# A change to a kernel

A Trainium2 kernel in raw Bass. Each change is traced through the code before it is run; then its result is given, and at the end why.

## The inputs

From the reference program:

~~~python
D_MODEL = 1024
BATCH = 1
SEQ = 512
DEPTH = 2
DEC_BATCH = 8
DEC_SEQ = 1
PAST_LEN = 1024
PAGE_SIZE = 128
N_PAGES = PAST_LEN // PAGE_SIZE
RG_WIDTH = D_MODEL
RG_BLOCKS = 8
RG_BLOCK_W = RG_WIDTH // RG_BLOCKS
RG_CONV_W = 4
RG_C = 8.0
GLA_HEADS = 4
GLA_DK = D_MODEL // (2 * GLA_HEADS)
GLA_DV = D_MODEL // GLA_HEADS
GLA_RANK = 16
GLA_TAU = 16.0
GLA_CHUNK = 64
NSA_HEADS = 16
NSA_KV_HEADS = 4
NSA_HPG = NSA_HEADS // NSA_KV_HEADS
NSA_DH = D_MODEL // NSA_HEADS
CMP_BLOCK = 32
CMP_STRIDE = 16
CMP_RATIO = CMP_BLOCK // CMP_STRIDE
SEL_BLOCK = 64
TOP_N = 16
WINDOW = 512
NSA_Q_BLOCK = 64
D_FF = ((8 * D_MODEL + 3 * 256 - 1) // (3 * 256)) * 256
KV_W = 2 * NSA_KV_HEADS * NSA_DH
IN_SIZES = (RG_WIDTH, RG_WIDTH,
            GLA_HEADS * GLA_DK, GLA_HEADS * GLA_DK, GLA_HEADS * GLA_DV, GLA_HEADS * GLA_DV, GLA_RANK,
            NSA_HEADS * NSA_DH, KV_W, KV_W, KV_W, 3 * NSA_HEADS,
            3 * D_MODEL)
D_IN = sum(IN_SIZES)
EPS = 1e-6
NEG = -1e30
~~~

The reference program's inputs, by name, type and shape:

~~~text
x_prompt: float32 [1, 512, 1024]
x_sample: float32 [8, 1, 1024]
cache_cmp_kv: float32 [2, 80, 128, 2, 4, 64]
cache_slc_kv: float32 [2, 80, 128, 2, 4, 64]
cache_win_kv: float32 [2, 8, 512, 2, 4, 64]
state_gla: float32 [2, 8, 4, 128, 256]
state_rglru: float32 [2, 8, 1024]
state_conv: float32 [2, 8, 3, 1024]
page_table: int32 [8, 8]
norm_mix_g: float32 [2, 1024]
w_in: float32 [2, 1024, 10816]
rg_conv_w: float32 [2, 4, 1024]
rg_conv_b: float32 [2, 1024]
rg_w_a: float32 [2, 8, 128, 128]
rg_b_a: float32 [2, 1024]
rg_w_x: float32 [2, 8, 128, 128]
rg_b_x: float32 [2, 1024]
rg_lambda: float32 [2, 1024]
gla_w_a: float32 [2, 16, 512]
gla_b_a: float32 [2, 512]
gla_norm_g: float32 [2, 256]
nsa_q_norm_g: float32 [2, 64]
nsa_k_norm_g: float32 [2, 3, 64]
nsa_phi_k: float32 [2, 32, 64, 64]
nsa_phi_v: float32 [2, 32, 64, 64]
nsa_cmp_pe: float32 [2, 2, 32, 64]
w_rg_out: float32 [2, 1024, 1024]
w_gla_out: float32 [2, 1024, 1024]
w_nsa_out: float32 [2, 1024, 1024]
w_out: float32 [2, 1024, 1024]
norm_ffn_g: float32 [2, 1024]
w_ffn_gate: float32 [2, 1024, 2816]
w_ffn_up: float32 [2, 1024, 2816]
w_ffn_down: float32 [2, 2816, 1024]
~~~

## The kernel

This version passes the check below. Parts that the changes do not touch are left out, as marked.

~~~python
import numpy as np
import concourse.bass as bass
from concourse import mybir
F32 = mybir.dt.float32
U8 = mybir.dt.uint8
I32 = mybir.dt.int32
U32 = mybir.dt.uint32
ALU = mybir.AluOpType
ACT = mybir.ActivationFunctionType
AX = mybir.AxisListType
P = 128
DM, T, NB, L = 1024, 512, 8, 2
TA = T + NB
KT = DM // P
NT = T // P
# ... lines 16 to 34 left out
PR = {"mix": 0, "ffn": 8, "cw": 16, "cb": 48, "ba": 56, "bx": 64, "lam": 72, "gba": 80, "gno": 84, "qn": 86, "kn": 87}
# ... lines 36 to 86 left out
        self.eng, self.sem, self.count = eng, sem, count
# ... lines 88 to 91 left out
    def wait(self, n=None):
# ... lines 93 to 96 left out
def slabs_of_layer():
# ... lines 98 to 119 left out
    for br, t in enumerate(("w_rg_out", "w_gla_out", "w_nsa_out")):
        for hf in range(2):
            add(f"mg{hf}{br}", "w_in", 0, KT, IN["merge"] + br * DM + 512 * hf, 512)
            add(f"mo{hf}{br}", t, 0, KT, 512 * hf, 512)
    for hf in range(2):
        add(f"wo{hf}", "w_out", 0, KT, 512 * hf, 512)
    marks.append(len(s))
    for c in range((FT + 3) // 4):
        w = min(512, FF - 512 * c)
        add(f"fg{c}", "w_ffn_gate", 0, KT, 512 * c, w)
        add(f"fu{c}", "w_ffn_up", 0, KT, 512 * c, w)
    for hf in range(2):
        for r in range(0, FT, 8):
            add(f"fd{hf}{r}", "w_ffn_down", r, min(8, FT - r), 512 * hf, 512)
    marks.append(len(s))
    return s, marks
def tiles_of_layer():
# ... lines 137 to 139 left out
    t += [(("gv", i, tt), "act") for i in range(2) for tt in range(NT + 1)]
    t += [(("gr", i), "act") for i in range(KT)]
    t += [(("gate", tt), "act") for tt in range(NT + 1)]
    t += [(("cmp", tt), "act") for tt in range(NT + 1)]
    t += [(("nq", i), "dve") for i in range(KT)]
    t += [((n, tt), "dve") for n in ("slc", "win") for tt in range(NT + 1)]
    for br in range(3):
# ... lines 147 to 153 stand in the diff
    return t
NSLOT = 3
def build(nc, A, O, C):
    sems = {}
    def sem(name):
        if name not in sems:
            sems[name] = nc.alloc_semaphore(name)
        return sems[name]
# ... lines 162 to 165 left out
    xT, hT, oaT, obT, ocT = (sb(n, [P, KT, TA]) for n in ("xT", "hT", "oaT", "obT", "ocT"))
# ... lines 167 to 176 left out
    rstd = sb("rstd", [P, 2, 8])
    ARENA = 15728
    arena = sb("arena", [P, ARENA])
    pair = [nc.alloc_psum_tensor(f"pair{i}", [P, 2, 512], F32) for i in range(4)]
    bank = [pair[i // 2][:, i % 2, :] for i in range(8)]
    gate_rows = nc.dram_tensor("gate_rows", [NB, 3 * NH], F32, kind="Internal").ap()
    cmp_rows = nc.dram_tensor("cmp_rows", [2, P, 2 * NB * NCS], F32, kind="Internal").ap()
    HA = TA // 2
    def both(i):
        return pair[i][:, :, 0:HA]
    def two(ap):
        return ap.rearrange("p (a b) -> p a b", a=2)
# ... lines 189 to 192 left out
    class Space:
        def __init__(self, flat):
            self.flat, self.at, self.end = flat, 0, flat.shape[1]
        def take(self, *dims):
            n = int(np.prod(dims))
            assert self.at + n <= self.end, (self.at, n, self.end)
            v = self.flat[:, self.at:self.at + n]
            self.at += n
            if len(dims) == 2:
                v = v.rearrange("p (a b) -> p a b", a=dims[0])
            if len(dims) == 3:
                v = v.rearrange("p (a b c) -> p a b c", a=dims[0], b=dims[1])
            if len(dims) == 4:
                v = v.rearrange("p (a b c d) -> p a b c d", a=dims[0], b=dims[1], c=dims[2])
            return v
    def flat(t):
        return t[:, :, :].rearrange("p a b -> p (a b)")
# ... lines 210 to 214 left out
    def pieces(name):
        return 4 if name.startswith("mo") and name.endswith("2") else 2 * KT if name.startswith("nq") else 1
    def slab_view(name):
        _, _, rt, _, w = SLABS[name]
        i = names.index(name)
        return ring[:, i % NSLOT, 0:rt * w].rearrange("p (k n) -> p k n", k=rt)
    def slab_ready(name):
        i = names.index(name)
        return sem(f"slab_in{i % NSLOT}"), 16 * sum(pieces(n) for n in names[i % NSLOT:i + 1:NSLOT])
    def slab_used(name):
        n, d = name.rstrip("0123456789"), name[len(name.rstrip("0123456789")):]
        if n in ("mg", "mo"):
            key = (n, int(d[0]), int(d[1]), 1)
        elif n == "gv":
            key = (n, int(d), NT)
        elif n in ("gate", "slc", "win", "cmp"):
# ... lines 231 to 236 stand in the diff
            key = (n, min(2 * int(d) + 1, FT // 2 - 1))
        else:
            key = (n, min(4 * int(d or 0) + 3, FT - 1))
        return sem("proj_done"), TI[key] + 1
    def load_slab(eng, name, l):
        t, r0, rt, c0, w = SLABS[name]
        i = names.index(name)
# ... lines 244 to 266 left out
    def proj_pair(key):
        return key[1] % 4 if key[0] == "fd" else TI[key] % 2
    def wait_proj_bank(pe, key):
        i = TI[key] - 2
        if key[0] == "fd":
            i = TI[("fd", 0)] - 1 if key[1] < 4 else TI[key] - 4
        if i < 0:
            return
        for e in ("act", "dve"):
            if key[0] == "fd" or TILES[i][1] == e:
                pe.wait_ge(sem(f"proj_read_{e}"), sum(1 for _, x in TILES[:i + 1] if x == e))
    def wait_proj(eng, key):
        eng.wait_ge(sem("proj_done"), TI[key] + 1)
    def proj_T(pe, key, lhs, rhs, nk=KT, m=P, made=None):
        wait_proj_bank(pe, key)
        o = proj_pair(key)
        for half in range(2):
            for k in range(nk):
                if made and half == 0:
                    pe.wait_ge(sem(made), k + 1)
                last = pe.matmul(pair[o][0:m, half, 0:HA], lhs(k), rhs[:, k, half * HA:(half + 1) * HA],
                                 start=(k == 0), stop=(k == nk - 1))
        last.then_inc(sem("proj_done"), 1)
    def proj_rows(pe, key, tt, slab, w):
        wait_proj_bank(pe, key)
        big = pair[proj_pair(key)][:, 0, :]
# ... lines 293 to 299 left out
                last = pe.matmul(big[0:rows, 0:w], hT[:, k, tt * P:tt * P + rows], slab[:, k, 0:w],
                                 start=(k == 0), stop=(k == KT - 1))
        last.then_inc(sem("proj_done"), 1)
    def quarters(key, tt, dst):
        big = pair[proj_pair(key)][:, 0, :]
        if tt < NT:
# ... lines 306 to 326 stand in the diff
    def nth_product(q, prod):
        return 7 * q + ORDER.index(prod)
    def step_bank(q, prod):
# ... lines 330 to 339 stand in the diff
        m, j, kh = int(name[1]) - 1, int(name[2]) - 1, half_tiles(q)
        col = 2 * P * (STEPS[q][-1] % 2) + m * P
        return slab_view(step_slab(q))[:, kh * j:kh * j + kh, col:col + P]
    def input_block(x, name):
        j, n, kh = int(name[1]) - 1, int(name[2]) - 1, x.shape[1] // 2
        return x[:, kh * j:kh * j + kh, n * HA:(n + 1) * HA]
    def wait_product(eng, q, prod):
        if prod == "P4":
            wait_proj(eng, STEPS[q])
        else:
            eng.wait_ge(sem("st_product"), 6 * q + ORDER.index(prod) + 1)
    def product(pe, q, prod, wsum, inputs, made=None):
        n, a, b = nth_product(q, prod), LEFT[prod], RIGHT[prod]
        x, xsum = inputs[set_of(q)]
        if n >= 8:
            q0, prod0 = (n - 8) // 7, ORDER[(n - 8) % 7]
            if prod0 == "P1":
                pe.wait_ge(sem("st_kept"), q0 + 1)
            else:
                pe.wait_ge(*sums_done(q0, LAST_READ[prod0]))
        if a[0] == "S":
            pe.wait_ge(sem("st_weights"), 4 * q + MADE_W[a])
            a = wsum(q, a)
# ... lines 363 to 369 stand in the diff
        kh = half_tiles(q)
        for k in range(kh):
            if made:
                pe.wait_ge(*normed(made, "h", k + 1))
            last = pe.matmul(step_bank(q, prod), a[:, k, :], b[:, k, :], start=(k == 0), stop=(k == kh - 1))
        last.then_inc(sem("proj_done" if prod == "P4" else "st_product"), 1)
    def weight_sums(dve, q, wsum):
        s_, v = slab_ready(step_slab(q))
        dve.wait_ge(s_, v)
        if q >= 2:
            wait_product(dve, q - 2, "P7")
        done = sem("st_weights")
        dve.tensor_tensor(wsum(q, "S1"), weight_block(q, "A21"), weight_block(q, "A22"), ALU.add).then_inc(done, 1)
        dve.tensor_tensor(wsum(q, "S3"), weight_block(q, "A11"), weight_block(q, "A21"), ALU.subtract).then_inc(done, 1)
        dve.wait_ge(done, 4 * q + MADE_W["S1"])
# ... lines 385 to 393 stand in the diff
        dve.wait_ge(done, n + MADE_X["T1"])
# ... lines 395 to 400 stand in the diff
    def quarters_of(t):
        return {"11": t[:, 0, 0:HA], "12": t[:, 0, HA:TA], "21": t[:, 1, 0:HA], "22": t[:, 1, HA:TA]}
    def add_product(dve, q, name, dst, a, prod, op=ALU.add, made=None):
        wait_product(dve, q, prod)
        if made:
            dve.wait_ge(*sums_done(q, made))
        dve.tensor_tensor(dst, a, step_bank(q, prod), op).then_inc(sem("st_sums"), 1)
    def stored_sums(dve, q, t):
        c_ = quarters_of(t)
        dve.wait_ge(sem("st_kept"), q + 1)
        add_product(dve, q, "U2", c_["21"], c_["11"], "P6")
        add_product(dve, q, "C11", c_["11"], c_["11"], "P2")
        add_product(dve, q, "U5", c_["22"], c_["21"], "P5", made="U2")
# ... lines 414 to 416 left out
        add_product(dve, q, "C21", c_["21"], c_["21"], "P4", ALU.subtract, made="U3")
        dve.wait_ge(*sums_done(q, "C21"))
    def added_sums(dve, q, t, u1, u2, u5):
        c_, done = quarters_of(t), sem("st_sums")
        dve.wait_ge(sem("st_kept"), q + 1)
        dve.tensor_tensor(c_["11"], c_["11"], u1, ALU.add).then_inc(done, 1)
        add_product(dve, q, "U2", u2, u1, "P6")
        add_product(dve, q, "C11", c_["11"], c_["11"], "P2", made="X11")
        add_product(dve, q, "U5", u5, u2, "P5", made="U2")
        add_product(dve, q, "C12", c_["12"], c_["12"], "P3", made="U5")
        dve.wait_ge(*sums_done(q, "C12"))
        dve.tensor_tensor(c_["12"], c_["12"], u5, ALU.add).then_inc(done, 1)
        add_product(dve, q, "C22", c_["22"], c_["22"], "P7")
        add_product(dve, q, "U3", u2, u2, "P7")
        dve.wait_ge(*sums_done(q, "C22"))
        dve.tensor_tensor(c_["22"], c_["22"], u5, ALU.add).then_inc(done, 1)
        dve.wait_ge(*sums_done(q, "U3"))
        dve.tensor_tensor(c_["21"], c_["21"], u2, ALU.add).then_inc(done, 1)
        add_product(dve, q, "C21", c_["21"], c_["21"], "P4", ALU.subtract, made="X21")
    def keep_first(act, q, dst):
        wait_product(act, q, "P1")
        act.activation(dst, step_bank(q, "P1"), ACT.Copy).then_inc(sem("st_kept"), 1)
    def open_slab(pe, name):
        s, v = slab_ready(name)
        pe.wait_ge(s, v)
        return slab_view(name)
    def bc(ap, n):
        return ap.unsqueeze(len(ap.shape)).to_broadcast(list(ap.shape) + [n])
    def rep(ap, n):
        return ap.unsqueeze(1).to_broadcast([ap.shape[0], n, ap.shape[1]])
    xr = arena[:, 0:5 * DM].rearrange("p (t n) -> p t n", t=5)
    lmask_in = arena[:, 5 * DM:6 * DM].bitcast(I32)
    pg_in = arena[:, 6 * DM:6 * DM + NB // 2 + NB * NPG].bitcast(I32)
    page_rows = NB // 2
    with nc.Block() as block:
        @block.sync
        def _(sp):
# ... lines 454 to 456 left out
            for ct in range(NB // 2):
                for b2 in range(2):
                    src = A["page_table"][2 * ct + b2].unsqueeze(1).to_broadcast([NPG, 8]).unsqueeze(2)
                    sp.dma_start(pg_in[b2 * 64:b2 * 64 + 64, ct:ct + 1], src,
                                 allow_slow_non_contiguous=True).then_inc(sem("pages_in"), 16)
            sp.dma_start(pg_in[:, NB // 2:], A["page_table"].rearrange("(a b) t -> a (b t)", a=1)
                         .to_broadcast([P, NB * NPG])).then_inc(sem("pages_in"), 16)
# ... lines 464 to 475 left out
        @block.vector
        def _(dve):
            for k in range(KT):
                dve.wait_ge(sem("io_turned"), k + 1)
                dve.tensor_copy(xT[:, k, 0:T], bank[k % 4][:, :])
                dve.tensor_copy(xT[:, k, T:TA], bank[4 + k % 4][:, 0:NB]).then_inc(sem("io_copied"), 1)
# ... lines 482 to 487 stand in the diff
    def norm_pe(pe, tag, ms):
        pe.wait_ge(*normed(tag, "sum", KT - 1))
        for tt, n in TOKENS:
            last = pe.matmul(bank[6][0:n, tt:tt + 1], ms[:, tt * P:tt * P + n], ones[:, 0:1], start=True, stop=True)
        last.then_inc(sem("norm_sum"), 1)
# ... lines 493 to 499 stand in the diff
        if k >= 2:
            act.wait_ge(*normed(tag, "sum", max(k - 2, 1)))
        act.activation(tag_sq[tag][k % 2], xT[:, k, :], ACT.Square).then_inc(sem("norm_sq"), 1)
    def add_square(dve, tag, k, ms):
        dve.wait_ge(*normed(tag, "sq", k + 1))
        if k >= 2:
            dve.wait_ge(*normed(tag, "sum", k - 1))
        dve.tensor_tensor(ms, tag_sq[tag][0] if k == 1 else ms, tag_sq[tag][k % 2], ALU.add
                          ).then_inc(sem("norm_sum"), 1)
# ... lines 509 to 511 left out
    def norm_root(act, tag):
        act.wait_ge(*normed(tag, "ms", 1))
        for ap in token_columns(rstd[:, 0, :]):
# ... lines 515 to 518 left out
    def norm_mean(dve, own, tag):
        dve.wait_ge(*normed(tag, "sum", KT))
        m, b = token_columns(rstd[:, 0, :]), token_columns(bank[6])
        own.tick(dve.tensor_scalar(m[0], b[0], 1.0 / DM, EPS, ALU.mult, ALU.add))
        own.wait()
        dve.tensor_scalar(m[1], b[1], 1.0 / DM, EPS, ALU.mult, ALU.add).then_inc(sem("norm_ms"), 1)
    def norm_dve(dve, own, tag, gain):
        dve.wait_ge(*normed(tag, "rt", 2))
        m, r = token_columns(rstd[:, 0, :]), token_columns(rstd[:, 1, :])
# ... lines 528 to 534 stand in the diff
    tag_sq = {}
    OCF, OBF = flat(ocT), flat(obT)
    with nc.Fori(0, L) as l:
        for cnt in own_counts.values():
            cnt[0] = 0
        sp0 = Space(arena[:, :])
        prow = sp0.take(P)
# ... lines 542 to 550 left out
        tag_sq["mix"] = [sp0.take(TA) for _ in range(2)]
# ... lines 552 to 554 left out
        AC, VB = ocT, obT
# ... lines 556 to 562 left out
        with nc.Block() as block:
            @block.sync
            def _(sp):
# ... lines 566 to 569 left out
                rows(PR["mix"], as_rows(A["norm_mix_g"][l]))
                rows(PR["ffn"], as_rows(A["norm_ffn_g"][l]))
# ... lines 572 to 585 left out
                for r in range(2):
                    sp.dma_start(kgain[:, r, :], A["nsa_k_norm_g"][l][r + 1].unsqueeze(0).to_broadcast([P, DH])
# ... lines 588 to 596 left out
            def _(pe):
                norm_pe(pe, "mix", ms0)
# ... lines 599 to 604 left out
                spread_roots_pe(pe, "mix")
                def gates(n):
# ... lines 607 to 612 left out
                    for j in range(2):
                        for half in range(2):
                            last = pe.matmul(pair[2 + j][:, half, 0:HA], gw[:, j, n, :],
                                             XC[n % 2][:, half * HA:(half + 1) * HA], start=True, stop=True)
                    last.then_inc(sem("rg_gate"), 1)
                for nm in ("rgx", "rgy"):
                    for i in range(2):
                        w = open_slab(pe, f"{nm}{i}")
                        for m in range(4):
                            n = 4 * i + m
                            proj_T(pe, (nm, n), lambda k: w[:, k, m * P:(m + 1) * P], hT,
# ... lines 624 to 628 left out
                ga, gk = open_slab(pe, "ga"), open_slab(pe, "gk")
                proj_T(pe, ("ga", 0), lambda k: ga[:, k, :], hT, m=RANK)
# ... lines 631 to 634 left out
                proj_T(pe, ("gk", 0), lambda k: gk[:, k, 0:P], hT)
            @block.scalar
            def _(act):
# ... lines 638 to 640 left out
                for k in range(KT):
                    square_tile(act, "mix", k)
                norm_root(act, "mix")
# ... lines 644 to 647 left out
                def evac_x(n):
# ... lines 649 to 651 left out
                    act.activation(two(XP[n % 2][:, 3:3 + TA]), both(proj_pair(("rgx", n))),
                                   ACT.Copy).then_inc(sem("proj_read_act"), 1)
                def gate_tanh(n):
# ... lines 655 to 658 left out
                    for j, (dst, b) in enumerate(((TR, 4), (TX, 5))):
                        act.activation(two(dst[n % 2]), both(2 + j), ACT.Tanh, scale=0.5,
# ... lines 661 to 671 left out
                def gelu(n):
                    wait_proj(act, ("rgy", n))
                    act.activation(two(oaT[:, n, :]), both(proj_pair(("rgy", n))),
# ... lines 675 to 688 left out
            def _(dve):
                own = Own(dve, sem("dve_own"), own_counts["dve"])
                for k in range(1, KT):
                    add_square(dve, "mix", k, ms0)
                norm_mean(dve, own, "mix")
# ... lines 694 to 698 left out
                norm_dve(dve, own, "mix", "mix")
                dve.wait_ge(sem("sp_ln"), 1)
                own(dve.tensor_scalar(pk[:, 3, :], pk[:, 1, :], 1.0, 1.0, ALU.add, ALU.subtract))
# ... lines 702 to 746 left out
                for n in range(KT):
# ... lines 748 to 755 left out
                    dve.tensor_tensor(oaT[:, n, :], oaT[:, n, :], XC[1], ALU.mult).then_inc(sem("rg_states"), 1)
                    dve.wait_ge(sem("rg_states"), n + 1)
        sp1 = Space(arena[:, :])
# ... lines 759 to 761 left out
        keep1 = sp1.at
# ... lines 763 to 771 left out
        oc1 = Space(OCF)
        NZ = oc1.take(GH * TA)
        oc1.at = 0
# ... lines 775 to 786 left out
        with nc.Block() as block:
# ... lines 788 to 798 left out
            def _(pe):
                w = open_slab(pe, "gk")
                for m in range(1, 4):
                    proj_T(pe, ("gk", m), lambda k: w[:, k, m * P:(m + 1) * P], hT)
                pe.wait_ge(sem("proj_read_act"), 2 * KT + 1)
                pe.wait_ge(sem("kc_in"), 16)
                for h in range(GH):
                    if h >= 2:
                        pe.wait_ge(sem("gl_z"), h - 1)
                    for half in range(2):
                        last = pe.matmul(pair[2 + h % 2][:, half, 0:HA], gwa[0:RANK, h * DK:(h + 1) * DK],
                                         GA[0:RANK, half * HA:(half + 1) * HA], start=True, stop=True)
                    last.then_inc(sem("gl_zp"), 1)
                w = open_slab(pe, "gq")
                for m in range(4):
                    proj_T(pe, ("gq", m), lambda k: w[:, k, m * P:(m + 1) * P], hT)
                for i in range(2):
                    w = open_slab(pe, f"gv{i}")
# ... lines 817 to 820 left out
                def gate_steps(m):
                    key = ("gr", m)
                    if m % 4 == 0:
                        gr[0] = open_slab(pe, f"gr{m // 4}")
# ... lines 825 to 827 left out
                    for half in range(2):
                        for k in range(KT):
                            last = pe.matmul(pair[proj_pair(key)][:, half, 0:HA], gr[0][:, k, m % 4 * P:(m % 4 + 1) * P],
                                             hT[:, k, half * HA:(half + 1) * HA], start=(k == 0), stop=(k == KT - 1))
# ... lines 832 to 834 left out
                def scores(h, i):
# ... lines 836 to 843 left out
                    for c_ in range(NT):
                        cs = slice(c_ * P, (c_ + 1) * P)
                        last = pe.matmul(bank[4 + v % 2][:, cs], kk[:, cs], qq[:, cs], start=True, stop=True)
                    last.then_inc(sem("gl_a"), 1)
                def turn_keys(h):
                    pe.wait_ge(sem("gl_kk"), h + 1)
                    for c_ in range(NT):
                        cs = slice(c_ * P, (c_ + 1) * P)
# ... lines 852 to 861 left out
                def outputs(h):
# ... lines 863 to 865 left out
                    for vh in range(2):
                        for c_ in range(NT):
                            cs = slice(c_ * P, (c_ + 1) * P)
# ... lines 869 to 883 left out
                def spread_roots(h):
                    pe.wait_ge(sem("gl_oms"), 2 * h + 2)
                    for c_ in range(NT):
                        last = pe.matmul(bank[7][:, c_ * P:(c_ + 1) * P],
                                         RS[:, 1, c_:c_ + 1].to_broadcast([P, P]), ident, start=True, stop=True)
# ... lines 889 to 912 left out
            def _(act):
                own = Own(act, sem("act_own"), own_counts["act"])
                def evac(key, dst, fn=ACT.Copy, scale=1.0):
                    wait_proj(act, key)
                    act.activation(two(dst), both(proj_pair(key)), fn, scale=scale).then_inc(sem("proj_read_act"), 1)
                wait_proj(act, ("ga", 0))
                act.activation(two(GA[0:RANK, :]), both(proj_pair(("ga", 0)))[0:RANK], ACT.Copy
# ... lines 920 to 941 left out
                def output_gate(m):
                    evac(("gr", m), obT[:, m, :])
# ... lines 944 to 958 left out
                def root_and_gate(h):
# ... lines 960 to 962 left out
                    o = obT[:, 2 * h:2 * h + 2, :]
# ... lines 964 to 987 left out
            def _(dve):
# ... lines 989 to 991 left out
                for ct in range(NB // 2):
                    own(dve.scalar_tensor_tensor(gather[:, 4 * ct:4 * ct + 4], pg_rows[:, ct:ct + 1].to_broadcast([P, 4]),
# ... lines 994 to 1000 left out
                for h in range(GH):
                    dve.wait_ge(sem("gl_zp"), h + 1)
                    dve.tensor_scalar(two(GB[:, h, :]), both(2 + h % 2), par[:, PR["gba"] + h:PR["gba"] + h + 1],
# ... lines 1004 to 1007 left out
                own(dve.scalar_tensor_tensor(GB, GB, 0.0, nz, ALU.min, ALU.subtract))
# ... lines 1009 to 1020 left out
                def diff(h, i):
                    u, half = h * NLV + i, LEVELS[i]
                    b, d = halves(GB[:, h, 0:T], half), halves(W[u % 2], half)
                    mid = b[:, :, 0, half - 1:half].to_broadcast([P, T // (2 * half), half])
                    own.tick(dve.tensor_tensor(d[:, :, 1, :], b[:, :, 1, :], mid, ALU.subtract))
                    dve.tensor_tensor(d[:, :, 0, :], mid, b[:, :, 0, :], ALU.subtract).then_inc(sem("gl_d"), 1)
# ... lines 1027 to 1045 left out
                def decay_logs(h):
                    b = chunks(GB[:, h, 0:T])
                    dve.tensor_tensor(chunks(KK), b[:, :, P - 1:P].to_broadcast([P, NT, P]), b,
                                      ALU.subtract).then_inc(sem("gl_ek"), 1)
# ... lines 1050 to 1122 left out
        sp2.at = keep1
# ... lines 1124 to 1251 left out
        P1 = [sp3.take(512) for _ in range(2)]
# ... lines 1253 to 1495 left out
        sp4.at = keep3
# ... lines 1497 to 1510 left out
        with nc.Block() as block:
# ... lines 1512 to 1515 left out
            def _(pe):
# ... lines 1517 to 1527 left out
                def sums(q):
# ... lines 1529 to 1555 left out
            def _(act):
                own = Own(act, sem("act_own"), own_counts["act"])
                def square(q):
                    act.wait_ge(sem("proj_read_dve"), sum(1 for k, e in TILES[:TI[chain[q]] + 1] if e == "dve"))
# ... lines 1560 to 1601 left out
            def _(dve):
                own = Own(dve, sem("dve_own"), own_counts["dve"])
                own(dve.tensor_scalar(qg, c("qsl"), par[:, PR["qn"]:PR["qn"] + 1], DH ** -0.5, ALU.mult, ALU.mult))
                def evac(q):
                    wait_proj(dve, chain[q])
                    src = pair[proj_pair(chain[q])]
                    if q >= KT:
# ... lines 1609 to 1615 left out
                        last.then_inc(sem("proj_read_dve"), 1)
                    else:
                        dve.tensor_copy(two(NQ[:, chain[q][1], :]), src[:, :, 0:HA]).then_inc(sem("proj_read_dve"), 1)
# ... lines 1619 to 1655 left out
        sp5.at = keep4
# ... lines 1657 to 1669 left out
        def before(size, g):
# ... lines 1671 to 1688 left out
        with nc.Block() as block:
# ... lines 1690 to 1695 left out
            def _(pe):
                def scores(g):
                    i, gp, br, pp = groups[g]
                    n = (i + 1) * P
                    for u in range(n_units(groups[g])):
                        a = u % 2
                        rows = slice(a * DH, (a + 1) * DH)
                        if g:
                            pe.wait_ge(sem("sa_read"), before(n_units, g - 1) + min(u + 1, n_units(groups[g - 1])))
# ... lines 1705 to 1713 left out
                def turn(g, half):
                    i, gp, br, pp = groups[g]
                    packed = n_turns(groups[g]) == 1
                    for a in range(2):
# ... lines 1718 to 1729 left out
                        pe.wait_ge(sem("sa_p"), before(n_soft, g) + u + 1)
                        at = half * (i + 1) if packed else 0
# ... lines 1732 to 1736 left out
                def values(g):
# ... lines 1738 to 1740 left out
                    for name in ("sa_pt_act", "sa_pt_dve"):
                        pe.wait_ge(sem(name), before(n_turns, g + 1))
# ... lines 1743 to 1772 left out
            def _(act):
                def exps(g, u):
                    s, st = SC[:, g % NSL], stat[:, g % NSL]
                    n = (groups[g][0] + 1) * P
                    act.wait_ge(sem("sa_read"), before(n_units, g) + u + 1)
                    act.activation(s[:, u, 0:n], s[:, u, 0:n], ACT.Exp, bias=st[:, u:u + 1], scale=-1.0,
                                   accum_out=st[:, 4 + u:5 + u]).then_inc(sem("sa_e"), 1)
                def comp_exps(g):
                    s = SC[:, g % NSL, 0, 0:2 * P]
                    act.wait_ge(sem("sa_read"), before(n_units, g + 1))
                    act.activation(s, s, ACT.Exp, scale=-1.0).then_inc(sem("sa_e"), 1)
                def copy(g, half):
# ... lines 1785 to 1787 left out
                    act.wait_ge(sem("sa_t_act"), before(n_turns, g) + half + 1)
# ... lines 1789 to 1811 left out
            def _(dve):
                own = Own(dve, sem("dve_own"), own_counts["dve"])
                nsl, dist, dcmp, mcmp = c("nsl"), c("dist"), c("dcmp"), c("mcmp")
                def slot_free(g):
                    if g >= NSL:
                        for name in ("sa_t_act", "sa_t_dve"):
                            dve.wait_ge(sem(name), before(n_turns, g - NSL + 1))
                def biased(g, u):
# ... lines 1820 to 1822 left out
                    dve.wait_ge(sem("sa_s"), before(n_units, g) + u + 1)
# ... lines 1824 to 1829 left out
                def comp_biased(g):
# ... lines 1831 to 1833 left out
                    dve.wait_ge(sem("sa_s"), before(n_units, g) + 2)
                    d = dcmp[:, i * NCP:(i + 1) * NCP].unsqueeze(1).unsqueeze(1).to_broadcast([P, 2, HPG, NCP])
                    dve.tensor_tensor(s.rearrange("p (a h n) -> p a h n", a=2, h=HPG),
                                      pair[0][:, :, 0:P].rearrange("p a (h n) -> p a h n", h=HPG), d, ALU.add
                                      ).then_inc(sem("sa_read"), 1)
                    dve.wait_ge(sem("sa_read"), before(n_units, g) + 1)
                    own(dve.tensor_tensor(heads8(s), heads8(s), bc(nsl[:, 8 * gp:8 * gp + 8], NCP), ALU.mult))
                    own(dve.reduce_max(st[:, 0:8], heads8(s), AX.X))
                    dve.tensor_tensor(heads8(s), bc(st[:, 0:8], NCP), heads8(s), ALU.subtract).then_inc(sem("sa_read"), 1)
                def comp_scale(g):
# ... lines 1844 to 1846 left out
                    dve.wait_ge(sem("sa_e"), before(n_exps, g) + 1)
# ... lines 1848 to 1856 left out
                def roots(g):
                    st = stat[:, g % NSL]
                    dve.wait_ge(sem("sa_e"), before(n_exps, g) + 4)
                    dve.reciprocal(st[:, 4:8], st[:, 4:8]).then_inc(sem("sa_r"), 1)
                def copy(g, half):
# ... lines 1862 to 1864 left out
                    dve.wait_ge(sem("sa_t_dve"), before(n_turns, g) + half + 1)
# ... lines 1866 to 1899 left out
        sp6 = Space(arena[:, :])
# ... lines 1901 to 1933 left out
        def wait_slot(eng, n):
            if NUR <= n < NKU + NUR:
                eng.wait_ge(sem("ku_turned"), 2 * (n - NUR) + 2)
            elif n >= NKU + NUR:
# ... lines 1938 to 1948 left out
        with nc.Block() as block:
            @block.sync
            def _(sp):
                for n in range(NKU + NVU):
# ... lines 1953 to 1960 left out
                    elif n < NKU:
# ... lines 1962 to 1987 left out
            def _(pe):
                def compressed_scores():
                    pe.wait_ge(sem("kc_in"), 48)
                    for u in range(2):
                        for gp in range(2):
                            for j in range(4):
                                rows = slice(32 * j, 32 * j + 32)
                                pe.matmul(bank[3][rows, 64:64 + NCS], QBD[:, 4 * u + j, gp, :], KC6[:, gp, 4 * u + j, :],
                                          start=(u == 0 and gp == 0), stop=(u == 1 and gp == 1))
                    for u in range(2):
                        for gp in range(2):
                            for j in range(4):
                                rows = slice(32 * j, 32 * j + 32)
# ... lines 2001 to 2069 left out
                for bp in range(NB // 2):
                    u = bp // 2
                    quads = [slice(32 * (2 * bp % 4 + e), 32 * (2 * bp % 4 + e) + 32) for e in range(2)]
# ... lines 2073 to 2114 left out
            def _(dve):
# ... lines 2116 to 2209 left out
                own(dve.tensor_tensor(OALL.rearrange("p (u g d) -> p u g d", u=2, g=G),
                                      pair[0][:, :, 0:256].rearrange("p u (g d) -> p u g d", g=G),
# ... lines 2212 to 2220 left out
        weights_space = Space(arena[:, ARENA - 8 * 4 * P:])
        WSUM = {(i, x): weights_space.take(4, P) for i in range(2) for x in ("S1", "S2", "S3", "S4")}
        def wsum(q, name):
            return WSUM[q % 2, name][:, 0:half_tiles(q), :]
        inputs = {}
        sp7 = Space(arena[:, 0:ARENA - 8 * 4 * P])
        MG = sp7.take(KT, TA)
        inputs["hm"] = input_tiles(hT, sp7)
        gate_space = Space(sp7.flat[:, sp7.at:])
        inputs["oa"] = input_tiles(oaT, sp7)
        inputs["ob"] = input_tiles(obT, Space(flat(oaT)))
# ... lines 2232 to 2241 stand in the diff
        ob5 = Space(flat(obT))
        inputs["f0"] = input_tiles(FA[:, 0:8, :], ob5)
        inputs["f8"] = input_tiles(FA[:, 8:16, :], Space(flat(ocT)))
        inputs["f16"] = input_tiles(FA[:, 16:FT, :], Space(flat(oaT)))
        KEPT = [ob5.take(HA) for _ in range(3)]
        def dve_reads(key):
            return sum(1 for _, e in TILES[:TI[key] + 1] if e == "dve")
        def act_reads(key):
            return sum(1 for _, e in TILES[:TI[key] + 1] if e == "act")
        with nc.Block() as block:
            @block.sync
            def _(sp):
                loads_of_phase(sp, 4, l)
            @block.tensor
            def _(pe):
                for q in range(len(MERGE_STEPS)):
# ... lines 2258 to 2269 stand in the diff
                for q, (n, hf, br, i) in enumerate(MERGE_STEPS):
                    if q >= 2 and (n == "mo" or br):
                        act.wait_ge(sem("proj_read_dve"), dve_reads(MERGE_STEPS[q - 1 - (n == "mo")]))
                    gate = MGATE if br else MG[:, 4 * hf + 2 * i:4 * hf + 2 * i + 2, :]
                    keep_first(act, q, gate[:, 0, 0:HA] if n == "mg" else TMP[:, 0, 0:HA])
# ... lines 2275 to 2283 stand in the diff
                input_sums(dve, "hm", inputs)
# ... lines 2285 to 2292 stand in the diff
                    merged = MG[:, 4 * hf + 2 * i:4 * hf + 2 * i + 2, :]
                    gate = MGATE if br else merged
                    stored_sums(dve, q, gate if n == "mg" else TMP)
                    if n == "mo":
                        dve.wait_ge(sem("proj_read_act"), act_reads(("mg", hf, br, i)))
                        if br == 0:
                            dve.tensor_tensor(merged, merged, TMP, ALU.mult).then_inc(sem("proj_read_dve"), 1)
                        else:
# ... lines 2301 to 2313 stand in the diff
                loads_of_phase(sp, 5, l)
# ... lines 2315 to 2324 stand in the diff
                        if n == "fd":
                            pe.wait_ge(sem("proj_read_dve"), dve_reads(("fu", min(k[1] // 2 + 4, FT // 2) - 1)))
                        product(pe, q, "P1", wsum, inputs)
                    for prod in ORDER[1:]:
                        product(pe, q, prod, wsum, inputs)
# ... lines 2330 to 2336 stand in the diff
                            act.wait_ge(sem("proj_read_dve"), dve_reads(("fu", k[0] - 1)))
                        keep_first(act, q, GATE[:, 0, 0:HA])
                        act.wait_ge(*sums_done(q, "C21"))
                        act.activation(GATE, GATE, ACT.Silu).then_inc(sem("proj_read_act"), 1)
                    elif n == "fu":
                        keep_first(act, q, FA[:, 2 * k[0], 0:HA])
                    else:
                        act.wait_ge(*sums_done(q - 1, "U2" if q > NTH["fd", 0, 0, 0] else "C21"))
                        keep_first(act, q, KEPT[0])
            @block.vector
# ... lines 2347 to 2357 stand in the diff
                    if n == "fg":
                        stored_sums(dve, q, GATE)
                    elif n == "fu":
                        i, up = k[0], FA[:, 2 * k[0]:2 * k[0] + 2, :]
                        stored_sums(dve, q, up)
                        dve.wait_ge(sem("proj_read_act"), act_reads(("fg", i)))
                        dve.tensor_tensor(up, up, GATE, ALU.mult).then_inc(sem("proj_read_dve"), 1)
                        if i in (3, 7, FT // 2 - 1):
                            dve.wait_ge(sem("proj_read_dve"), dve_reads(("fu", i)))
                            input_sums(dve, {3: "f0", 7: "f8"}.get(i, "f16"), inputs)
                    else:
                        j = 4 * k[0] + 2 * k[2]
                        added_sums(dve, q, xT[:, j:j + 2, :], *KEPT)
# ... lines 2371 to 2379 left out
    yr = arena[:, 0:5 * DM].rearrange("p (t n) -> p t n", t=5)
    y_turned, y_copied, y_out = sem("io_turned"), sem("io_copied"), sem("io_moved")
    with nc.Block() as block:
        @block.tensor
        def _(pe):
            for tt in range(NT + 1):
# ... lines 2386 to 2388 left out
                for k in range(KT):
                    last = pe.transpose(bank[2 * (tt % 4) + k // 4][0:n, (k % 4) * P:(k % 4 + 1) * P],
                                        xT[:, k, tt * P:tt * P + n], ident)
                last.then_inc(y_turned, 1)
        @block.vector
        def _(dve):
            for tt in range(NT + 1):
                n = P if tt < NT else NB
                dve.wait_ge(y_turned, tt + 1)
                dve.tensor_copy(yr[0:n, tt, :].rearrange("p (a b) -> p a b", a=2), pair[tt % 4][0:n, :, :]
# ... lines 2399 to 2416 left out
def kernel(**inputs):
# ... lines 2418 to 2424 left out
    for name, a in [(n, inputs[n]) for n in _INS] + [("con", con), ("lmask", lmask)]:
# ... lines 2426 to 2430 left out
        outs[name] = nc.dram_tensor(f"out_{name}_dram", shape, _mybir.dt.from_np(_np.dtype("float32")),
                                    kind="ExternalOutput").ap()
# ... lines 2433 to 2435 left out
~~~

## The check

Each version is built for the chip and then run in the instruction-level simulator with its race detector on. The run must end, and the outputs must be finite and agree with the reference within bounds. A version can fail by a data race, a semaphore race, a deadlock, NaN or inf, wrong values, a read of memory that it has not written, or a refusal by the build. The simulator fills memory that was never written with NaN and refuses most reads of bytes that still belong to an earlier tile.

## Change 1, to the kernel above

~~~diff
--- before.py
+++ after.py
@@ -147,7 +147,7 @@
         for hf in range(2):
             for i in range(2):
                 t += [(("mg", hf, br, i), "act"), (("mo", hf, br, i), "dve")]
-    t += [(("wo", i), "dve") for i in range(KT)]
+    t += [(("wo", hf, i), "sums") for hf in range(2) for i in range(2)]
     for i in range(FT // 2):
         t += [(("fg", i), "act"), (("fu", i), "dve")]
     t += [(("fd", hf, r, i), "dve") for hf in range(2) for r in range(0, FT, 8) for i in range(2)]
@@ -231,6 +231,8 @@
             key = (n, NT)
         elif n == "ga":
             key = (n, 0)
+        elif n == "wo":
+            key = (n, int(d), 1)
         elif n == "fd":
             key = (n, int(d[0]), int(d[1:]), 1)
         elif n in ("fg", "fu"):
@@ -306,21 +308,24 @@
             return [(dst, big)]
         return [(dst[:, j * P:(j + 1) * P], big[32 * j:32 * j + NB, 0:P]) for j in range(4)]
     MERGE_STEPS = [(n, hf, br, i) for br in range(3) for hf in range(2) for i in range(2) for n in ("mg", "mo")]
+    WO_STEPS = [("wo", hf, i) for hf in range(2) for i in range(2)]
     FFN_STEPS = [(n, i) for i in range(FT // 2) for n in ("fg", "fu")]
     DOWN_STEPS = [("fd", hf, r, i) for hf in range(2) for r in range(0, FT, 8) for i in range(2)]
-    STEPS = MERGE_STEPS + FFN_STEPS + DOWN_STEPS
+    STEPS = MERGE_STEPS + WO_STEPS + FFN_STEPS + DOWN_STEPS
+    N_WO, N_FFN = len(MERGE_STEPS), len(MERGE_STEPS) + len(WO_STEPS)
     NTH = {key: q for q, key in enumerate(STEPS)}
-    SETS = ["hm", "oa", "ob", "oc", "hf", "f0", "f8", "f16"]
+    SETS = ["hm", "oa", "ob", "oc", "wo", "hf", "f0", "f8", "f16"]
     ORDER = ("P1", "P2", "P5", "P6", "P3", "P7", "P4")
     LEFT = {"P1": "A11", "P2": "A12", "P3": "S4", "P4": "A22", "P5": "S1", "P6": "S2", "P7": "S3"}
     RIGHT = {"P1": "B11", "P2": "B21", "P3": "B22", "P4": "T4", "P5": "T1", "P6": "T2", "P7": "T3"}
     MADE_W = {"S1": 1, "S3": 2, "S2": 3, "S4": 4}
     MADE_X = {"T3": 1, "T1": 2, "T2": 3, "T4": 4}
+    MADE_MERGED = {"T1": 1, "T3": 5, "T2": 6, "T4": 7}
     STORED = ("U2", "C11", "U5", "C12", "C22", "U3", "C21")
     ADDED = ("X11", "U2", "C11", "U5", "C12", "X12", "C22", "U3", "X22", "X21", "C21")
     LAST_READ = {"P2": "C11", "P5": "U5", "P6": "U2", "P3": "C12", "P7": "U3", "P4": "C21"}
     def sums_of(q):
-        return ADDED if STEPS[q][0] == "fd" else STORED
+        return ADDED if STEPS[q][0] in ("fd", "wo") else STORED
     SUMS_BEFORE = [sum(len(sums_of(x)) for x in range(q)) for q in range(len(STEPS))]
     def sums_done(q, name):
         return sem("st_sums"), SUMS_BEFORE[q] + sums_of(q).index(name) + 1
@@ -330,10 +335,12 @@
         return bank[nth_product(q, prod) % 8][:, 0:HA]
     def step_slab(q):
         n, *k = STEPS[q]
+        if n == "wo":
+            return f"wo{k[0]}"
         return f"{n}{k[0] // 2}" if n in ("fg", "fu") else f"{n}{k[0]}{k[1]}"
     def set_of(q):
         n, *k = STEPS[q]
-        return {"mg": "hm", "fg": "hf", "fu": "hf"}.get(n) or (("oa", "ob", "oc")[k[1]] if n == "mo" else f"f{k[1]}")
+        return {"mg": "hm", "fg": "hf", "fu": "hf", "wo": "wo"}.get(n) or (("oa", "ob", "oc")[k[1]] if n == "mo" else f"f{k[1]}")
     def half_tiles(q):
         return min(8, FT - STEPS[q][2]) // 2 if STEPS[q][0] == "fd" else 4
     def weight_block(q, name):
@@ -363,7 +370,7 @@
         else:
             a = weight_block(q, a)
         if b[0] == "T":
-            pe.wait_ge(sem("st_inputs"), 4 * SETS.index(set_of(q)) + MADE_X[b])
+            pe.wait_ge(*input_made(set_of(q), b))
             b = xsum[b]
         else:
             b = input_block(x, b)
@@ -385,9 +392,13 @@
         dve.tensor_tensor(wsum(q, "S2"), wsum(q, "S1"), weight_block(q, "A11"), ALU.subtract).then_inc(done, 1)
         dve.wait_ge(done, 4 * q + MADE_W["S2"])
         dve.tensor_tensor(wsum(q, "S4"), weight_block(q, "A12"), wsum(q, "S2"), ALU.subtract).then_inc(done, 1)
+    def input_made(name, t):
+        at = SETS.index(name)
+        before = 4 * at + (len(MADE_MERGED) + 2 - 4 if at > SETS.index("wo") else 0)
+        return sem("st_inputs"), before + (MADE_MERGED if name == "wo" else MADE_X)[t]
     def input_sums(dve, name, inputs):
         x, xsum = inputs[name]
-        n, done = 4 * SETS.index(name), sem("st_inputs")
+        n, done = input_made(name, "T3")[1] - 1, sem("st_inputs")
         dve.tensor_tensor(xsum["T3"], input_block(x, "B22"), input_block(x, "B12"), ALU.subtract).then_inc(done, 1)
         dve.wait_ge(done, n + MADE_X["T3"])
         dve.tensor_tensor(xsum["T1"], input_block(x, "B12"), input_block(x, "B11"), ALU.subtract).then_inc(done, 1)
@@ -395,6 +406,22 @@
         dve.tensor_tensor(xsum["T2"], input_block(x, "B22"), xsum["T1"], ALU.subtract).then_inc(done, 1)
         dve.wait_ge(done, n + MADE_X["T2"])
         dve.tensor_tensor(xsum["T4"], xsum["T2"], input_block(x, "B21"), ALU.subtract).then_inc(done, 1)
+    def merged_first(dve, inputs):
+        x, xsum = inputs["wo"]
+        dve.tensor_tensor(xsum["T1"], input_block(x, "B12"), input_block(x, "B11"), ALU.subtract
+                          ).then_inc(sem("st_inputs"), 1)
+    def merged_second(dve, i, inputs):
+        x, xsum = inputs["wo"]
+        done, n = input_made("wo", "T1")
+        ks = slice(2 * i, 2 * i + 2)
+        dve.wait_ge(done, n)
+        dve.tensor_tensor(xsum["T3"][:, ks, :], input_block(x, "B22")[:, ks, :], input_block(x, "B12")[:, ks, :],
+                          ALU.subtract).then_inc(done, 1)
+        dve.tensor_tensor(xsum["T2"][:, ks, :], input_block(x, "B22")[:, ks, :], xsum["T1"][:, ks, :],
+                          ALU.subtract).then_inc(done, 1)
+        dve.wait_ge(done, n + 3 * i + 2)
+        dve.tensor_tensor(xsum["T4"][:, ks, :], xsum["T2"][:, ks, :], input_block(x, "B21")[:, ks, :],
+                          ALU.subtract).then_inc(done, 1)
     def input_tiles(x, space):
         kh = x.shape[1] // 2
         return x, {"T1": input_block(x, "B12"), **{t: space.take(kh, HA) for t in ("T3", "T2", "T4")}}
@@ -482,6 +509,7 @@
             dve.tensor_copy(lmask[:, :], lmask_in)
             dve.wait_ge(sem("pages_in"), 16 * (NB + 1))
             dve.tensor_copy(pg_rows[:, :], pg_in)
+    ROOT_PAIR = {"mix": 2, "ffn": 0}
     PER_NORM = {"sum": KT + 1, "sq": KT, "ms": 2, "rt": 2, "h": KT}
     def normed(tag, what, n):
         return sem(f"norm_{what}"), n + (PER_NORM[what] if tag == "ffn" else 0)
@@ -493,7 +521,7 @@
     def spread_roots_pe(pe, tag):
         pe.wait_ge(*normed(tag, "ms", 2))
         for tt, n in TOKENS:
-            last = pe.matmul(bank[4 + tt // NT][:, tt % NT * P:tt % NT * P + n], rstd[0:n, 1, tt:tt + 1].to_broadcast([n, P]),
+            last = pe.matmul(bank[ROOT_PAIR[tag] * 2 + tt // NT][:, tt % NT * P:tt % NT * P + n], rstd[0:n, 1, tt:tt + 1].to_broadcast([n, P]),
                              ident[0:n, 0:n], start=True, stop=True)
         last.then_inc(sem("norm_sum"), 1)
     def square_tile(act, tag, k):
@@ -528,7 +556,7 @@
         own(dve.reciprocal(r[0], m[0]))
         dve.reciprocal(r[1], m[1]).then_inc(sem("norm_ms"), 1)
         dve.wait_ge(*normed(tag, "sum", KT + 1))
-        both_banks = pair[2].rearrange("p a n -> p (a n)")[:, 0:TA]
+        both_banks = pair[ROOT_PAIR[tag]].rearrange("p a n -> p (a n)")[:, 0:TA]
         for k in range(KT):
             dve.scalar_tensor_tensor(hT[:, k, :], xT[:, k, :], par[:, PR[gain] + k:PR[gain] + k + 1], both_banks,
                                      ALU.mult, ALU.mult).then_inc(sem("norm_h"), 1)
@@ -2232,10 +2260,14 @@
         inputs["oc"] = input_tiles(ocT, Space(flat(obT)))
         MGATE = gate_space.take(2, TA)
         TMP = sp7.take(2, TA)
+        oa4, ob4 = Space(flat(oaT)), Space(flat(obT)[:, 3 * 4 * HA:])
+        inputs["wo"] = MG, {t: oa4.take(4, HA) for t in ("T1", "T3", "T2", "T4")}
+        MKEPT = [ob4.take(HA) for _ in range(3)]
+        hm4 = Space(arena[:, KT * TA:])
+        tag_sq["ffn"] = [hm4.take(TA) for _ in range(2)]
+        ms8 = hm4.take(TA)
         sp8 = Space(arena[:, :])
         FA = sp8.take(FT, TA)
-        tag_sq["ffn"] = [sp8.take(TA) for _ in range(2)]
-        ms8 = sp8.take(TA)
         oa5 = Space(flat(oaT))
         inputs["hf"] = input_tiles(hT, oa5)
         GATE = oa5.take(2, TA)
@@ -2258,12 +2290,13 @@
                     open_slab(pe, step_slab(q))
                     for prod in ORDER:
                         product(pe, q, prod, wsum, inputs)
-                pe.wait_ge(sem("proj_read_dve"), dve_reads(MERGE_STEPS[-1]))
-                for hf in range(2):
-                    w = open_slab(pe, f"wo{hf}")
-                    for m in range(4):
-                        j = 4 * hf + m
-                        proj_T(pe, ("wo", j), lambda k: w[:, k, m * P:(m + 1) * P], MG)
+                pe.wait_ge(sem("proj_read_dve"), dve_reads(("mo", 0, 2, 1)))
+                for q in range(N_WO, N_FFN):
+                    open_slab(pe, step_slab(q))
+                    product(pe, q, "P1", wsum, inputs)
+                    pe.wait_ge(sem("proj_read_dve"), dve_reads(MERGE_STEPS[-1]))
+                    for prod in ORDER[1:]:
+                        product(pe, q, prod, wsum, inputs)
                 norm_pe(pe, "ffn", ms8)
             @block.scalar
             def _(act):
@@ -2275,9 +2308,16 @@
                     if n == "mg":
                         act.wait_ge(*sums_done(q, "C21"))
                         act.activation(gate, gate, ACT.Sigmoid).then_inc(sem("proj_read_act"), 1)
-                for k in range(KT):
-                    act.wait_ge(sem("proj_read_dve"), dve_reads(("wo", k)))
-                    square_tile(act, "ffn", k)
+                for q in range(N_WO, N_FFN):
+                    act.wait_ge(*sums_done(q - 1, "U2" if q > N_WO else "C21"))
+                    keep_first(act, q, MKEPT[0])
+                    if q > N_WO:
+                        act.wait_ge(*sums_done(q - 1, "C21"))
+                        for k in range(2):
+                            square_tile(act, "ffn", 2 * (q - 1 - N_WO) + k)
+                act.wait_ge(*sums_done(N_FFN - 1, "C21"))
+                for k in range(2):
+                    square_tile(act, "ffn", KT - 2 + k)
             @block.vector
             def _(dve):
                 weight_sums(dve, 0, wsum)
@@ -2285,8 +2325,14 @@
                 weight_sums(dve, 1, wsum)
                 input_sums(dve, "oa", inputs)
                 for q, (n, hf, br, i) in enumerate(MERGE_STEPS):
-                    if 1 <= q < len(MERGE_STEPS) - 1:
+                    if q >= 1:
                         weight_sums(dve, q + 1, wsum)
+                    if q == N_WO - 2:
+                        dve.wait_ge(sem("proj_read_dve"), dve_reads(("mo", 0, 2, 1)))
+                        merged_first(dve, inputs)
+                    if q == N_WO - 1:
+                        dve.wait_ge(sem("proj_read_dve"), dve_reads(("mo", 1, 2, 0)))
+                        merged_second(dve, 0, inputs)
                     if q in (8, 16):
                         wait_product(dve, q - 1, "P4")
                         input_sums(dve, ("ob", "oc")[q // 8 - 1], inputs)
@@ -2301,13 +2347,20 @@
                             dve.tensor_tensor(TMP, TMP, MGATE, ALU.mult).then_inc(sem("merged"), 1)
                             dve.wait_ge(sem("merged"), 4 * (br - 1) + 2 * hf + i + 1)
                             dve.tensor_tensor(merged, merged, TMP, ALU.add).then_inc(sem("proj_read_dve"), 1)
-                for j in range(KT):
-                    wait_proj(dve, ("wo", j))
-                    dve.tensor_tensor(two(xT[:, j, :]), both(proj_pair(("wo", j))), two(xT[:, j, :]), ALU.add
-                                      ).then_inc(sem("proj_read_dve"), 1)
-                    if j >= 2:
-                        add_square(dve, "ffn", j - 1, ms8)
-                add_square(dve, "ffn", KT - 1, ms8)
+                dve.wait_ge(sem("proj_read_dve"), dve_reads(MERGE_STEPS[-1]))
+                merged_second(dve, 1, inputs)
+                for q in range(N_WO, N_FFN):
+                    if q + 1 < N_FFN:
+                        weight_sums(dve, q + 1, wsum)
+                    j = 2 * (q - N_WO)
+                    added_sums(dve, q, xT[:, j:j + 2, :], *MKEPT)
+                    if j == 2:
+                        add_square(dve, "ffn", 1, ms8)
+                    if j > 2:
+                        for k in range(j - 2, j):
+                            add_square(dve, "ffn", k, ms8)
+                for k in range(KT - 2, KT):
+                    add_square(dve, "ffn", k, ms8)
         with nc.Block() as block:
             @block.sync
             def _(sp):
@@ -2315,10 +2368,10 @@
             @block.tensor
             def _(pe):
                 spread_roots_pe(pe, "ffn")
-                for q in range(len(MERGE_STEPS), len(STEPS)):
+                for q in range(N_FFN, len(STEPS)):
                     n, *k = STEPS[q]
                     open_slab(pe, step_slab(q))
-                    if q == len(MERGE_STEPS):
+                    if q == N_FFN:
                         product(pe, q, "P1", wsum, inputs, made="ffn")
                         pe.wait_ge(*normed("ffn", "h", KT))
                     else:
@@ -2330,7 +2383,7 @@
             @block.scalar
             def _(act):
                 norm_root(act, "ffn")
-                for q in range(len(MERGE_STEPS), len(STEPS)):
+                for q in range(N_FFN, len(STEPS)):
                     n, *k = STEPS[q]
                     if n == "fg":
                         if k[0]:
@@ -2347,11 +2400,11 @@
             def _(dve):
                 own = Own(dve, sem("dve_own"), own_counts["dve"])
                 norm_mean(dve, own, "ffn")
-                weight_sums(dve, len(MERGE_STEPS), wsum)
+                weight_sums(dve, N_FFN, wsum)
                 norm_dve(dve, own, "ffn", "ffn")
                 dve.wait_ge(*normed("ffn", "h", KT))
                 input_sums(dve, "hf", inputs)
-                for q in range(len(MERGE_STEPS), len(STEPS)):
+                for q in range(N_FFN, len(STEPS)):
                     n, *k = STEPS[q]
                     if q + 1 < len(STEPS):
                         weight_sums(dve, q + 1, wsum)
~~~

### Trace

1. The diff, in order.
- Tile list: eight `wo` tiles drained by "dve" become four keys `("wo", hf, i)` tagged "sums".
- `slab_used`: key `("wo", hf, 1)`.
- `STEPS` gains four `WO_STEPS` at q=24..27 (`N_WO`=24, `N_FFN`=28); `SETS` gains "wo"; `sums_of` gives wo the `ADDED` list.
- `product` waits through `input_made`; new `merged_first`/`merged_second` increment `st_inputs`.
- `ROOT_PAIR`: the ffn root spread moves from `pair[2]` to `pair[0]`.
- Buffers: `inputs["wo"]` T tiles in `oaT`, `MKEPT` in `obT`, `tag_sq["ffn"]` and `ms8` in the arena at `KT*TA`.
- PE, ACT and DVE merge bodies, then FFN bodies with `N_FFN`.

2. `st_inputs` counts. `SETS`: hm 0, oa 1, ob 2, oc 3, wo 4, hf 5. For wo, before=16: T1=17, T3=21, T2=22, T4=23. Increments: `merged_first` gives 17; `merged_second(0)` gives T3 18, T2 19, T4 20; `merged_second(1)` gives 21, 22, 23. The wait before T4 is n+3i+2: 17+2=19 and 17+5=22, both right. hf: before = 20+(4+2-4=2... `len(MADE_MERGED)` is 4, so 4+2-4=2)=22, whereas the real total after wo is 16+7=23. Does the extra matter?

3. hf by hand. `input_made("hf","T3")` = 22+1 = 23, so `n`=22 in `input_sums`. `len(MADE_MERGED)` with four keys {T1,T3,T2,T4}: 4. wo contributes 1+3+3=7 increments, 3 beyond four; the formula adds 2. The count is therefore one short for every later set.
 hf increments: T3 reaches 24, T1 25, T2 26, T4 27. The waits are `done >= n+MADE_X["T3"]` = 23, already satisfied before T3 is issued; `n+MADE_X["T1"]` = 24, met by T3 and not T1; `n+MADE_X["T2"]`=25, met by T1 only.

4. What the weak waits leave open. In `input_sums`, T1 is taken in place: `input_tiles` maps "T1" to `input_block(x,"B12")`, and T3 reads B12. So T1 overwrites B12 after waiting for 23, a value already standing before T3 ran; that write-after-read is on one queue. T2 reads `xsum["T1"]` after waiting 24, which only T3 supplies; T1's write is not waited for. The Trainium skill's Vector page says the drain does not make a same-engine read-after-write safe, and asks for a semaphore. T4 likewise reads T2 after 25, T1's increment. Does any other wait lie between? The printed body has only these waits; T1, T2, T4 are adjacent apart from them.

5. PE side. `product` for hf waits `input_made("hf", b)`: T1 = 22+2=24, T2=25, T3=23, T4=26. T3's 23 stands before hf's T3 is written at 24, so P7 may read unwritten or old bytes. ORDER puts P5 (T1) first: the wait of 24 is met by T3's completion while T1 may still be in flight. DVE to PE without an order is a cross-engine race on B12. Is another PE wait covering it? P5 of step 28 also waits `st_weights` for S1, made by `weight_sums(N_FFN)` before `norm_dve`, so it covers nothing. `step_bank` waits concern `n>=8`: n=7*28+2, from step 27, no link to T1. So P5 reads T1 with nothing ordering it.

6. Could the total be different, with `at > index` for f0, f8, f16? f0: before=24+2=26, while 27 stands after hf; the same shift. The recount of wo: `merged_first` one instruction, `merged_second` three instructions with one `then_inc` each, called at q==23 with 0 and after the loop with 1. Seven stands. `MADE_MERGED` ends at 7, agreeing with 23-16. So the formula's `len+2-4` would need 5 keys to be right. 7. The wo phase itself, briefly.
- `merged_first` at q=22 waits for `("mo",0,2,1)`, q=19, which finishes MG tiles 0 to 3. `merged_second(0)` at q=23 waits for q=21, tiles 4 and 5. Both are earlier DVE work, so no cycle.
- The T tiles take 16·HA = 8·TA, exactly `oaT`; the `ob` tiles there are last used at q=15. `MKEPT` starts past the `oc` tiles' 12·HA in `obT`, and 12+3 ≤ 16.
- `wo0` P1 reads MG tiles 0 to 3 only; the later products wait for the last merge.
- `tag_sq["ffn"]` and `ms8` take the old `hm` sums, 6·TA wide, last used by mg at q=22.
- Step 28's P1 has n=196, bank 4, so the root in `pair[0]` (banks 0, 1) is clear of it; P3 in bank 0 comes after the wait on `normed("ffn","h",KT)`.
These places close.

8. Weighing. The `st_inputs` base for hf, f0, f8 and f16 is one too low, so the waits pass early and nothing can hang on them. On every schedule the T2 subtraction of hf reads T1 without a wait on its write, and P5 of step 28 has the same gap across engines. Wrong values could follow, but the race detector should meet the unordered pair first. All increments of `st_inputs` come from one queue in order, so the complaint should concern memory and not the semaphore. The forecast is a data race on the hf input sums.

Verdict before the run: it fails with a data race (chance of passing: 4 in 100).

### Result

The version failed with a data race.

~~~text
RaceCondition: Single-core race (core 0)
READ(hT) without proper synchronization with prior op WRITE(hT) which is DVE instruction #1595, but this READ is only synchronized with DVE instructions through #1594.
Prior Instruction I-14761 : DVE TensorTensor wait:S[st_inputs]>=23 out=[dt.float32@hT_set+260:[[4160, 128], [520, 4], [1, 260]]] in=[dt.float32@hT_set+260:[[4160, 128], [520, 4], [1, 260]], dt.float32@hT_set:[[4160, 128], [520, 4], [1, 260]]] op=AluOpType.subtract  update:S[st_inputs]++1
Current Instruction I-14763 : DVE TensorTensor wait:S[st_inputs]>=24 out=[dt.float32@oaT_set+1040:[[4160, 128], [1, 1040]]] in=[dt.float32@hT_set+2340:[[4160, 128], [520, 4], [1, 260]], dt.float32@hT_set+260:[[4160, 128], [520, 4], [1, 260]]] op=AluOpType.subtract  update:S[st_inputs]++1
~~~

## Trying a fix

Steps 3 and 4 found it: I-14761 is hf's T1, DVE #1595, written over B12; I-14763 is T2, whose `st_inputs` wait of 24 is met by T3, #1594. The repair must give later sets wo's full seven increments, correcting DVE and PE waits together.

~~~diff
--- before.py
+++ after.py
@@ -395,5 +395,5 @@
     def input_made(name, t):
         at = SETS.index(name)
-        before = 4 * at + (len(MADE_MERGED) + 2 - 4 if at > SETS.index("wo") else 0)
+        before = 4 * at + (max(MADE_MERGED.values()) - 4 if at > SETS.index("wo") else 0)
         return sem("st_inputs"), before + (MADE_MERGED if name == "wo" else MADE_X)[t]
     def input_sums(dve, name, inputs):
~~~

For hf the base becomes 20 + 3 = 23, so T3, T1, T2 and T4 stand at 24 to 27 and each wait names its own producer; f0 starts at 27, f8 at 31, f16 at 35. Every raised count is reached by the printed increments, so no deadlock should follow. The wo phase, its buffers and banks recount cleanly. A second fault that the race hid, most likely in left-out lines, remains the risk. Chance of passing: 88 in 100.

The patched version passed the check.

The run confirms the base of 23 for "hf"; no second fault showed. It does not test the four waits one by one, and the patched version was not run on a chip. The patch cures the fault: each wait on `st_inputs` again demands its own producer's increment, on DVE and on PE. It adds no order beyond that and gives up no part of the change. "f0", "f8" and "f16" are mended by the same line.

## Why change 1 failed

The rule is that a wait for at least a count orders a reader after a write only if the count cannot be reached without that write's increment, or without one that is itself ordered after that write. It comes from the code's arithmetic and the race message. Before the change every set made four increments in `input_sums`, so `4 * SETS.index(name)` was the exact base and each wait named its own producer.

A chip could be harmed: the Vector page of the Trainium skill reports stale same-engine reads without a semaphore between consecutive ops, and P5 on PE can also run before T1 lands (not run).

The trace in hindsight. The forecast of a data race on the hf input sums was right, and steps 3 and 4 decided it. Step 5 is false in "P7 may read unwritten or old bytes". `ORDER` puts P5 before P7 on PE, and P5's wait is met only after hf's T3, so T3 has landed by then; its remark on P5 and T1 holds. Step 7's merge, space and bank checks agree with the pass of the patched version, which changes the base alone. Step 5's PE race goes with the same repair.

To carry over. When one producer's number of increments on a shared semaphore changes, count its increments by hand and compare the base used for every later waiter; a base one too low lets each wait be met by the increment before its own producer's.
